# A change to a kernel

A Trainium2 kernel in Tile. Each change is traced through the code before it is run; then its result is given, and at the end why.

## The inputs

From the reference program:

~~~python
D_MODEL = 1024
BATCH = 1
SEQ = 256
DEPTH = 1
N_HEADS_A = 8
N_KV_HEADS_A = 2
HEAD_DIM_A = 64
IDX_HEADS = 8
IDX_DIM = 64
TOPK_MAX = 256
Q_BLOCK = 128
CONV_CH = 512
CONV_WIDTH = 31
N_MEM = 256
MEM_HEADS = 4
MEM_HEAD_DIM = 128
N_BRANCHES = 3
N_GROUPS = 4
EXPERTS_PER_GROUP = 8
N_EXPERTS = N_GROUPS * EXPERTS_PER_GROUP
TOP_K_INNER = 2
D_FF_EXPERT = 256
ROPE_THETA = 10000.0
EPS = 1e-6
SPLIT_SIZES = (
    N_HEADS_A * HEAD_DIM_A,
    N_KV_HEADS_A * HEAD_DIM_A,
    N_KV_HEADS_A * HEAD_DIM_A,
    IDX_HEADS * IDX_DIM,
    IDX_DIM,
    IDX_HEADS,
    2 * CONV_CH,
    MEM_HEADS * MEM_HEAD_DIM,
    N_BRANCHES * D_MODEL,
)
IN_COLS = sum(SPLIT_SIZES)
DEPTH_2 = 2
HEAD_DIM = 64
MIX_WIDTH = D_MODEL
ATT_Q_HEADS = (MIX_WIDTH // 2) // HEAD_DIM
ATT_KV_HEADS = 2
ATT_GROUP = ATT_Q_HEADS // ATT_KV_HEADS
ATT_WIDTH = ATT_Q_HEADS * HEAD_DIM
ATT_KV_WIDTH = ATT_KV_HEADS * HEAD_DIM
WINDOW = 128
BLOCK = 128
RWKV_HEADS = (MIX_WIDTH // 4) // HEAD_DIM
N_MOD = 9
def setup_inputs(seed=0):
    out = dict(first_inputs(seed))
    for name, value in second_inputs(seed + 1).items():
        if name != "x":
            out[name + "_2"] = value
    return out
def setup_inputs(seed=0):
    import zlib
    import numpy as np
    out = dict(_drawn_inputs(seed))
    spreads = {}
    factors = {'b_gate': 8.0,
     'ln_b': 4.933,
     'g_mem': 3.443,
     'g_qm': 8.0,
     'g_km': 3.572,
     'b_re': 8.0,
     'att_q_gain_2': 7.604,
     'att_k_gain_2': 7.569,
     'att_sinks_2': 12.271,
     'rwkv_w_w2_2': 8.0,
     'rwkv_a0_2': 3.63,
     'rwkv_a_w2_2': 4.054,
     'rwkv_k_k_2': 2.67,
     'rwkv_gn_w_2': 3.482,
     'rwkv_gn_b_2': 21.868}
    for name, (base, spread) in spreads.items():
        noise = np.random.default_rng([zlib.crc32(name.encode()), seed]).standard_normal(out[name].shape)
        drawn = base * np.exp(spread * noise) if base else spread * noise
        out[name] = __import__('jax').numpy.asarray(drawn.astype(out[name].dtype))
    for name, factor in factors.items():
        out[name] = (out[name] * factor).astype(out[name].dtype)
    return out
~~~

## The kernel

This version passes the check below. Parts that the changes do not touch are left out, as marked.

~~~python
import math
from contextlib import ExitStack, contextmanager
import numpy as np
import concourse.bacc as bacc
import concourse.bass as bass
import concourse.tile as tile
from concourse import mybir
from concourse.bass_utils import run_bass_kernel_spmd
F32 = mybir.dt.float32
F32R = mybir.dt.float32r
I32 = mybir.dt.int32
AF = mybir.ActivationFunctionType
ALU = mybir.AluOpType
AX = mybir.AxisListType
PSUM = bass.MemoryType.PSUM
P = 128
D = 1024
KT = D // P
S = 256
NT = S // P
DFF = 2816
FT = DFF // P
EPS = 1e-6
GN_EPS = 64e-5
NEG = -1e30
GONE = -3e38
CAP = 32
CHUNK = 2048
BEHIND = 2000
TAPS = 1000
AHEAD = 300
B1P = 4
MXP = 1
NX = 4
LEAD = 2
AM = 1
ADA = 5
AP = (0, 2)
MEM_SCALE = 128 ** -0.5
def _offsets(spec):
    off, at = {}, 0
    for name, n in spec:
        off[name] = (at, n)
        at += n
    return off, at
PV_SPEC = [("ident", 128), ("ones", 1), ("g_mix", 8), ("g_mem", 8), ("g_ffn", 8), ("b_gate", 24), ("conv_w", 124), ("conv_b", 4),
           ("ln_g", 4), ("ln_b", 4), ("c", 8)]
for _l in range(2):
    PV_SPEC += [(f"b_ada{_l}", 72), (f"g_ffn1{_l}", 8), (f"g_mix{_l}", 8), (f"g_ffn2{_l}", 8),
                (f"conv_w{_l}", 6), (f"mu{_l}", 8), (f"a0{_l}", 2), (f"k_k{_l}", 2), (f"k_a{_l}", 2),
                (f"r_k{_l}", 2), (f"gn_w{_l}", 2), (f"gn_b{_l}", 2)]
PV_OFF, PV_N = _offsets(PV_SPEC)
BV_SPEC = [("g_qa", 64), ("g_k3", 192), ("g_qm", 128), ("g_km", 128), ("b_r", 36)]
for _l in range(2):
    BV_SPEC += [(f"sinks{_l}", 8), (f"q_gain{_l}", 64), (f"k_gain{_l}", 64)]
BV_OFF, BV_N = _offsets(BV_SPEC)
CS_SPEC = [("rope", 256), ("bias", 512), ("tri", 256), ("blk", 128),
           ("iota", 32)]
CS_OFF, CS_N = _offsets(CS_SPEC)
def _constants():
    c = np.zeros((P, CS_N), np.float32)
    def put(name, a):
        o, n = CS_OFF[name]
        c[:, o : o + n] = np.asarray(a, np.float32).reshape(P, n)
    p = np.arange(P)
    inv = np.float32(10000.0) ** (-np.arange(32, dtype=np.float32) / np.float32(32))
    ang = np.arange(S, dtype=np.float32)[:, None] * inv[None, :].astype(np.float32)
    cs, sn = np.cos(ang), np.sin(ang)
    rope = np.concatenate([cs, cs, -sn, sn], axis=1).reshape(NT, P, 128).transpose(1, 0, 2)
    put("rope", rope)
    causal = np.where(p[None, :] <= p[:, None], 0.0, NEG)
    prev = np.where(p[None, :] > p[:, None], 0.0, NEG)
    put("bias", np.concatenate([np.zeros((P, P)), causal, prev, causal], axis=1))
    strict = (p[:, None] < p[None, :]).astype(np.float32)
    incl = (p[:, None] <= p[None, :]).astype(np.float32)
    put("tri", np.concatenate([strict, incl], axis=1))
    put("blk", (p[:, None] // 64 == p[None, :] // 64))
    put("iota", np.broadcast_to(np.arange(32), (P, 32)))
    return c
def _level_masks():
    p = np.arange(P)
    lv = []
    for l in range(7):
        s, t = p[:, None] >> l, p[None, :] >> l
        lv.append(((s >> 1) == (t >> 1)) & (s % 2 == 0) & (t % 2 == 1))
    return np.concatenate(lv, axis=1).astype(np.float32)
class Stream:
    def __init__(self, K, name):
        self.K, self.ap, self.at, self.live = K, K.aps[name], 0, None
    def raw(self):
        n = self.ap.shape[-1]
        t = self.K.wraw.tile([P, CHUNK], F32, tag="w", name=f"w{self.K.uid()}")
        self.K.nc.sync.dma_start(t[:, :n], self.ap[self.at])
        self.at += 1
        return t
    def split(self):
        n = self.ap.shape[-1]
        w = self.raw()
        out = []
        half = n // 2
        self.K.fill(1)
        for i in range(2):
            out.append(self.K.split(w[:, i * half : (i + 1) * half], half))
        return out
    def tiles(self):
        while True:
            for hi, lo in self.split():
                for j in range(hi.shape[-1] // P):
                    yield hi[:, j * P : (j + 1) * P], lo[:, j * P : (j + 1) * P]
class Kern:
    def __init__(self, ctx, tc, aps):
        self.ctx, self.tc, self.nc, self.aps = ctx, tc, tc.nc, aps
        self.n = 0
        self.filler = None
        self.px, self.bank = "", "pb"
        self.pool_split, self.nsplit = 0, 0
        self.bufs = {"sq": 2, "nt": 2, "adap": 1, "pa": 3, "pb": 1}
        nc = self.nc
        pool = lambda name, bufs, **k: ctx.enter_context(tc.tile_pool(name=name, bufs=bufs, **k))
        self.const = pool("const", 1)
        self.wraw = pool("wraw", 5)
        self.wsp = pool("wsp", 3)
        self.xp = pool("xp", 1)
        self.hp = pool("hp", 2)
        self.small = pool("small", 3)
        self.pmm = pool("pmm", 3, space=PSUM)
        self.paux = pool("paux", 4, space=PSUM)
        cs = self.const.tile([P, CS_N], F32, name="cs")
        pv = self.const.tile([P, PV_N], F32, name="pv")
        bv = self.const.tile([P, BV_N], F32, name="bv")
        nc.scalar.dma_start(pv, aps["pv"])
        nc.scalar.dma_start(cs, aps["cs"])
        nc.scalar.dma_start(bv, aps["bv"])
        self.cs_t, self.pv_t, self.bv_t = cs, pv, bv
        self.ident = self.PV("ident")
        self.ones = self.PV("ones")
        self.mod = [self.const.tile([P, 72], F32, name=f"mod{l}") for l in range(2)]
        self.ada_s = [Stream(self, f"w_ada{l}") for l in range(2)]
        self.mhalf = self.const.tile([P, 8], F32, name="mhalf")
        nc.gpsimd.memset(self.mhalf, -0.5)
    def uid(self):
        self.n += 1
        return self.n
    def C(self, name):
        o, n = CS_OFF[name]
        return self.cs_t[:, o : o + n]
    def PV(self, name):
        o, n = PV_OFF[name]
        return self.pv_t[:, o : o + n]
    def BV(self, name):
        o, n = BV_OFF[name]
        return self.bv_t[:, o : o + n]
    @contextmanager
    def on(self, name, bank):
        old = self.px, self.bank
        self.px, self.bank = name, bank
        yield
        self.px, self.bank = old
    def T(self, pool, shape, tag, dt=F32):
        if tag in ("g1", "g2", "b4", "ca", "cyt", "cy") or pool is self.small:
            tag = self.px + tag
        kw = {"bufs": self.bufs[tag]} if tag in self.bufs else {}
        return pool.tile(shape, dt, tag=tag, name=f"{tag}{self.uid()}", **kw)
    def S(self, n, tag="sm"):
        return self.T(self.small, [P, n], f"{tag}{n}")
    def mm(self):
        return self.T(self.pmm, [P, 512], "mm")
    def aux(self):
        return self.T(self.paux, [P, 512], self.bank)
    def split(self, w, n):
        hi = self.T(self.wsp, [P, CHUNK // 2], "wh", F32R)
        lo = self.T(self.wsp, [P, CHUNK // 2], "wl", F32R)
        self.nc.scalar.activation(hi[:, :n], w, AF.Copy)
        self.nsplit += 1
        eng = self.nc.gpsimd if self.pool_split and self.nsplit % self.pool_split == 0 else self.nc.vector
        eng.tensor_tensor(lo[:, :n], w, hi[:, :n].bitcast(F32), op=ALU.subtract)
        return hi[:, :n], lo[:, :n]
    def mm3(self, out, a, b, start, stop):
        nc = self.nc
        nc.tensor.matmul(out, a[0], b[0], start=start, stop=False)
        nc.tensor.matmul(out, a[0], b[1], start=False, stop=False)
        nc.tensor.matmul(out, a[1], b[0], start=False, stop=stop)
    def X(self):
        hi, lo = self.T(self.xp, [P, KT, S], "xh", F32R), self.T(self.xp, [P, KT, S], "xl", F32R)
        return [hi[:, k, :] for k in range(KT)], [lo[:, k, :] for k in range(KT)], (hi, lo)
    def fm(self, tiles, n, kts, X, consume, lead=False):
        for i in range(0, n, 2):
            if lead and i == 0:
                ps = [self.mm()[:, :S], self.mm()[:, :S]]
                ws = [next(tiles) for _ in range(2 * kts)]
                order = [(j, kt) for kt in range(kts) for j in range(2)]
            else:
                both = self.mm()
                ps = [both[:, :S], both[:, S:]]
                ws = None
                order = [(j, kt) for j in range(2) for kt in range(kts)]
            for j, kt in order:
                w = ws[j * kts + kt] if ws else next(tiles)
                self.mm3(ps[j], w, (X[0][kt], X[1][kt]), kt == 0, kt == kts - 1)
            consume(i, ps)
    def fm_raw(self, tiles, n, kts, X, consume):
        for i in range(0, n, 2):
            ps = [self.T(self.paux, [P, 512], "pa") if i % 4 == 0 else self.mm() for _ in range(2)]
            ps = [p[:, : S + 2] for p in ps]
            ws = [next(tiles) for _ in range(2 * kts)] if i < LEAD else None
            order = [(j, kt) for kt in range(kts) for j in range(2)] if ws else [(j, kt) for j in range(2) for kt in range(kts)]
            for j, kt in order:
                w = ws[j * kts + kt] if ws else next(tiles)
                self.mm3(ps[j], w, (X[0][kt], X[1][kt]), kt == 0, kt == kts - 1)
            consume(i, ps)
    def tm(self, stream, n, X, nchunk=2):
        ps = [self.mm()[:, :n] for _ in range(NT)]
        kt = 0
        for c in range(nchunk):
            for hi, lo in stream.split():
                for j in range(KT // nchunk // 2):
                    for tt in range(NT):
                        s = slice(tt * P, tt * P + P)
                        self.mm3(ps[tt], (X[0][kt][:, s], X[1][kt][:, s]),
                                 (hi[:, j * n : (j + 1) * n], lo[:, j * n : (j + 1) * n]), kt == 0, kt == KT - 1)
                    kt += 1
        return ps
    def rstd(self, ssq, n, scale, eps):
        t = self.S(n)
        r = self.S(n)
        self.nc.vector.tensor_scalar(t, ssq, scale, eps, op0=ALU.mult, op1=ALU.add)
        self.nc.gpsimd.tensor_tensor(r, t, self.mhalf[:, :n], op=ALU.pow)
        return r
    def tok_bc(self, r):
        ps = self.aux()[:, :S]
        for tt in range(NT):
            self.nc.tensor.matmul(ps[:, tt * P : tt * P + P], r[:, tt : tt + 1].to_broadcast([P, P]), self.ident,
                                  start=True, stop=True)
        return ps
    def tok_rstd(self, src, kts, scale, eps):
        ssq = [self.aux()[:, :1], self.mm()[:, :1]]
        with self.tc.high_priority(AHEAD):
            for kt in range(kts):
                sq = self.T(self.xp, [P, S], "sq")
                self.nc.scalar.activation(sq, src[:, kt, :], AF.Square)
                for tt in range(NT):
                    self.nc.tensor.matmul(ssq[tt], sq[:, tt * P : tt * P + P], self.ones,
                                          start=kt == 0, stop=kt == kts - 1)
        t = self.S(NT)
# ... lines 245 to 249 left out
    def rms_stats(self, src, kts, scale, eps):
        return self.tok_bc(self.tok_rstd(src, kts, scale, eps))
    def scaled(self, sc, out, src, g, sh):
        nc = self.nc
        hi, lo = out
        with self.tc.high_priority(AHEAD):
            if sh is not None:
                s2 = sh.unsqueeze(2).to_broadcast([P, KT, 2])
                nc.scalar.copy(hi[:, :, S:], s2)
                nc.vector.tensor_sub(lo[:, :, S:], s2, hi[:, :, S:].bitcast(F32))
            for kt in range(KT):
                nc.scalar.activation(hi[:, kt, :S], src[:, kt, :], AF.Copy, scale=g[:, kt : kt + 1])
                nc.vector.scalar_tensor_tensor(lo[:, kt, :S], src[:, kt, :], g[:, kt : kt + 1], hi[:, kt, :S].bitcast(F32),
                                               op0=ALU.mult, op1=ALU.subtract)
        rb = self.T(sc, [P, S], "rb")
        nc.scalar.copy(rb, self.rms_stats(src, KT, 1.0 / D, EPS))
        return rb
    def norm(self, src, g, sh, X):
        nc = self.nc
        self.apply(src, g, sh, self.rms_stats(src, KT, 1.0 / D, EPS), X)
    def apply(self, src, g, sh, r, X):
        nc = self.nc
        for kt in range(KT):
            t = self.T(self.xp, [P, S], "nt")
            nc.vector.scalar_tensor_tensor(t, src[:, kt, :], g[:, kt : kt + 1], r, op0=ALU.mult, op1=ALU.mult)
            hi, lo = X[0][kt], X[1][kt]
            if sh is None:
                nc.scalar.activation(hi, t, AF.Copy)
                nc.vector.tensor_sub(lo, t, hi.bitcast(F32))
            else:
                s = sh[:, kt : kt + 1]
                nc.scalar.activation(hi, t, AF.Identity, bias=s, scale=1.0)
                nc.vector.scalar_tensor_tensor(lo, t, s, hi.bitcast(F32), op0=ALU.add, op1=ALU.subtract)
    def hilo(self, ps, hi, lo):
        self.nc.scalar.activation(hi, ps, AF.Copy)
        self.nc.vector.tensor_sub(lo, ps, hi.bitcast(F32))
# ... lines 286 to 300 left out
    def rope(self, pool, src, cos, sin, heads, out):
        nc = self.nc
        t = self.T(pool, [P, heads, 64], "g2" if heads > 4 else "g1")
        nc.vector.tensor_tensor(out, src, cos, op=ALU.mult)
        nc.vector.tensor_tensor(t[:, :, 0:32], src[:, :, 32:64], sin[:, :, 0:32], op=ALU.mult)
        nc.vector.tensor_tensor(t[:, :, 32:64], src[:, :, 0:32], sin[:, :, 32:64], op=ALU.mult)
        nc.vector.tensor_add(out, out, t)
    def head_rms(self, pool, ps, heads, hd, out):
        nc = self.nc
        n = heads * hd
        sq = self.T(pool, [P, n], "g2")
        nc.scalar.activation(sq, ps, AF.Square)
        ssq = self.S(heads)
        nc.vector.reduce_sum(ssq, sq.rearrange("p (h d) -> p h d", h=heads), axis=AX.X)
        r = self.rstd(ssq, heads, 1.0 / hd, EPS)
        nc.vector.tensor_tensor(out, ps.rearrange("p (h d) -> p h d", h=heads),
                                r.unsqueeze(2).to_broadcast([P, heads, hd]), op=ALU.mult)
    def tposes(self, srcs):
        ps = self.aux()
        for i, s in enumerate(srcs):
            self.nc.tensor.transpose(ps[:, i * P : i * P + P], s, self.ident)
        return ps
    def pipe(self, units):
        live = []
        for u in units:
            next(u)
            live.append(u)
            if len(live) > 1:
                next(live.pop(0), None)
        for u in live:
            next(u, None)
    def softmax(self, s, sm, nkt, pT, t):
        nc = self.nc
        rc = self.S(2, "rc")
        nc.vector.reciprocal(rc, sm)
        nc.gpsimd.tensor_tensor(s, s, rc.unsqueeze(2).to_broadcast([P, 2, nkt * P]), op=ALU.mult)
        yield
        tp = self.tposes([s[:, a, kt * P : kt * P + P] for kt in range(nkt) for a in range(2)])
        tp = tp.rearrange("p (k a b) -> p k a b", k=2, a=2)
        for kt in range(nkt):
            nc.scalar.copy(pT[kt][:, :, t, :], tp[:, kt])
    def attention(self, pool, qT, kb, vtok, bias, sink, out_hi, out_lo):
        nc = self.nc
        def unit(tt, t, pT):
            nkt = tt + 1
            nk = P * nkt
            ps = self.aux()[:, : 2 * nk].rearrange("p (a b) -> p a b", a=2)
            nc.tensor.matmul(ps, qT[:, t, tt * P : tt * P + P], kb[:, :, :nk], start=True, stop=True)
            s = self.T(pool, [P, 2, nk], "g2")
            nc.vector.scalar_tensor_tensor(s, ps, 0.125, bias[tt].unsqueeze(1).to_broadcast([P, 2, nk]),
                                           op0=ALU.mult, op1=ALU.add)
            mx = self.S(2, "mx")
            nc.vector.reduce_max(mx, s, axis=AX.X)
            if sink is not None:
                snk = sink.rearrange("p (a b) -> p b a", a=2)[:, t, :]
                nc.vector.tensor_tensor(mx, mx, snk, op=ALU.max)
            nmx = self.S(2, "nm")
            nc.vector.tensor_scalar_mul(nmx, mx, -1.0)
            sm = self.S(2, "es")
            for a in range(2):
                nc.scalar.activation(s[:, a, :], s[:, a, :], AF.Exp, bias=nmx[:, a : a + 1], scale=1.0,
                                     accum_out=sm[:, a : a + 1])
            if sink is not None:
                e = self.S(2, "se")
                nc.vector.tensor_add(e, snk, nmx)
                nc.scalar.activation(e, e, AF.Exp)
                nc.vector.tensor_add(sm, sm, e)
            yield from self.softmax(s, sm, nkt, pT, t)
            if t < 3:
                return
            po = self.aux()
            for kv in range(2):
                for kt in range(nkt):
                    nc.tensor.matmul(po[kv * 64 : kv * 64 + 64, :], vtok[:, kt, kv * 64 : kv * 64 + 64],
                                     pT[kt][:, kv].rearrange("p t q -> p (t q)"), start=kt == 0, stop=kt == nkt - 1)
            sl = slice(tt * P, tt * P + P)
            self.hilo(po.rearrange("p (t q) -> p t q", t=4), out_hi[:, :, sl], out_lo[:, :, sl])
        def units():
            for tt in range(NT):
                pT = [self.T(pool, [P, 2, 4, P], "b4") for _ in range(tt + 1)]
                for t in range(4):
                    yield unit(tt, t, pT)
        self.pipe(units())
    def block1(self):
        nc, aps = self.nc, self.aps
        with ExitStack() as es:
            self.bufs.update(dg1=3, dg2=3, db4=3, mg2=2, mb4=4, cg1=2, o8=4)
            sc = es.enter_context(self.tc.tile_pool(name="b1", bufs=1))
            o8 = lambda dt=F32: self.T(sc, [P, 2, 4, S], "o8", dt)
            xT = self.T(self.hp, [P, KT, S], "h")
            for q in range(2):
                nc.sync.dma_start(xT[:, 4 * q : 4 * q + 4, :], aps["xT"][:, 4 * q : 4 * q + 4, :])
            raw = [o8(F32R).rearrange("p a k s -> p (a k) s") for _ in range(2)]
            rb = self.scaled(sc, raw, xT, self.PV("g_mix"), None)
            raw = [[t[:, k, :] for k in range(KT)] for t in raw]
            X = self.X()
            self.apply(xT, self.PV("g_mix"), None, rb, X)
            self.ada_start()
            self.pool_split = B1P
            with self.on("c", "pb"):
                u = self.conv_glu(sc, raw, rb)
                mT = self.T(self.wraw, [P, KT, S], "w")
                nc.sync.dma_start(mT, aps["mT"])
                with self.tc.high_priority(-TAPS):
                    y = self.conv_taps(sc, u, self.T(self.hp, [P, KT, S], "h")[:, :4, :])
            with self.on("m", "pb"):
                hi, lo = (o8(F32R).rearrange("p a k s -> p (a k) s") for _ in range(2))
                M = [hi[:, k, :] for k in range(KT)], [lo[:, k, :] for k in range(KT)]
                with self.on("", "pb"):
                    self.norm(mT, self.PV("g_mem"), None, M)
            with self.on("d", "pa"):
                qiT, qaT, kba, kbi, va, wi = self.dsa_in(sc, X)
                oa = o8(F32R)
                bias = self.dsa_index(sc, qiT, kbi, wi)
                self.attention(sc, qaT, kba, va, bias, None, oa[:, 0], oa[:, 1])
            with self.on("m", "pb"):
                kmT, vm = self.memory_kv(sc, M)
                qmT = self.memory_q(sc, X)
            with self.on("c", "adap"):
                ob = o8(F32R)
                self.conv_norm(sc, y, ob)
            with self.on("m", "pb"):
                om = o8(F32R)
                self.memory_attention(sc, kmT, vm, qmT, om)
            self.pool_split = 0
            bg = self.half_vec(self.PV("b_gate"), 24)
            gm = o8().rearrange("p a k s -> p (a k) s")
            acc = self.T(self.hp, [P, KT, S], "h")
            gs, bs = Stream(self, "w_gt").tiles(), Stream(self, "w_br").tiles()
            def gate(b, dst):
                def f(i, ps):
                    for j in range(2):
                        col = b * KT + i + j
                        nc.scalar.activation(dst(i + j), ps[j], AF.Tanh, bias=bg[:, col : col + 1], scale=0.5)
                return f
            def mult(g, ps):
                nc.vector.scalar_tensor_tensor(g, g, 1.0, ps, op0=ALU.add, op1=ALU.mult)
            def branch_b(i, ps):
                for j in range(2):
                    mult(gm[:, i + j, :], ps[j])
            def branch_m(i, ps):
                for j in range(2):
                    mult(acc[:, i + j, :], ps[j])
                    nc.gpsimd.tensor_tensor(acc[:, i + j, :], acc[:, i + j, :], gm[:, i + j, :], op=ALU.add)
            self.fm(gs, KT, KT, X, gate(1, lambda n: gm[:, n, :]))
            self.fm(gs, KT, KT, X, gate(2, lambda n: acc[:, n, :]))
            self.fm(bs, KT, 4, self.rows(ob), branch_b)
            self.fm(bs, KT, 4, self.rows(om), branch_m)
            for p in range(0, KT, 2):
                th = [self.T(self.xp, [P, S], "nt") for _ in range(2)]
                def branch_a(i, ps):
                    for j in range(2):
                        mult(th[j], ps[j])
                        nc.vector.tensor_add(acc[:, p + j, :], acc[:, p + j, :], th[j])
                self.fm(gs, 2, KT, X, lambda i, ps: gate(0, lambda n: th[n % 2])(p, ps))
                self.fm(bs, 2, 4, self.rows(oa), branch_a)
            M = self.X()
            for n in range(KT):
                self.hilo(acc[:, n, :], M[0][n], M[1][n])
            def resid(i, ps):
                for j in range(2):
                    h = xT[:, i + j, :]
                    nc.vector.scalar_tensor_tensor(h, ps[j], 0.5, h, op0=ALU.mult, op1=ALU.add)
            self.fm(Stream(self, "w_o").tiles(), KT, KT, M, resid)
            return xT
    def dsa_in(self, sc, X):
# ... lines 467 to 475 left out
        wi = self.T(sc, [P, NT, 8], "wi")
        ps = self.tm(Stream(self, "w_ka"), 328, X)
        for tt in range(NT):
            sl = slice(tt * P, tt * P + P)
# ... lines 480 to 491 left out
        def heads_q(stream, norm):
# ... lines 493 to 509 left out
            return qT
        qiT = heads_q(Stream(self, "w_qi"), False)
        qaT = heads_q(Stream(self, "w_qa"), True)
        return qiT, qaT, kba, kbi, va, wi
    def dsa_index(self, sc, qiT, kbi, wi):
# ... lines 515 to 540 left out
    def half_vec(self, v, n):
        t = self.T(self.small, [P, n], f"hv{n}")
        self.nc.vector.tensor_scalar_mul(t, v, 0.5)
        return t
    def rows(self, o):
        return [o[:, 0, k, :] for k in range(4)], [o[:, 1, k, :] for k in range(4)]
    def mem_heads(self, sc, ps, tt, out, gain):
        nc = self.nc
        n = self.T(sc, [P, 4, P], "g2")
        self.head_rms(sc, ps, 4, P, n)
        if gain is not None:
            nc.gpsimd.tensor_tensor(n, n, gain.unsqueeze(1).to_broadcast([P, 4, P]), op=ALU.mult)
        tp = self.tposes([n[:, h, :] for h in range(4)])
        nc.scalar.copy(out[:, :, tt * P : tt * P + P], tp.rearrange("p (h q) -> p h q", h=4))
    def memory_kv(self, sc, M):
# ... lines 556 to 559 left out
        vt = self.T(sc, [P, NT, 512], "b4")
        ps = self.tm(Stream(self, "w_km"), 512, M)
        for tt in range(NT):
            self.mem_heads(sc, ps[tt], tt, kT, gg)
        ps = self.tm(Stream(self, "w_vm"), 512, M)
        for tt in range(NT):
            nc.scalar.copy(vt[:, tt, :], ps[tt])
        return kT, vt
    def memory_q(self, sc, X):
        ps = self.tm(Stream(self, "w_qm"), 512, X)
        qT = self.T(sc, [P, 4, S], "b4")
        for tt in range(NT):
            self.mem_heads(sc, ps[tt], tt, qT, None)
        return qT
    def memory_attention(self, sc, kT, vt, qT, o):
        nc = self.nc
        sca = MEM_SCALE
        def unit(h2, tt, pT):
            ps = self.aux().rearrange("p (a b) -> p a b", a=2)
            for a in range(2):
                h = 2 * h2 + a
                nc.tensor.matmul(ps[:, a, :], qT[:, h, tt * P : tt * P + P], kT[:, h, :], start=True, stop=True)
            mx, sm = self.S(2, "mx"), self.S(2, "es")
            nc.vector.reduce_max(mx, ps, axis=AX.X)
            nc.vector.tensor_scalar_mul(mx, mx, -sca)
            s = self.T(sc, [P, 2, S], "g2")
            for a in range(2):
                nc.scalar.activation(s[:, a, :], ps[:, a, :], AF.Exp, bias=mx[:, a : a + 1], scale=sca,
                                     accum_out=sm[:, a : a + 1])
            yield from self.softmax(s, sm, NT, pT, tt)
            if tt == 0:
                return
            po = self.aux().rearrange("p (a q) -> p a q", a=2)
            for a in range(2):
                h = 2 * h2 + a
                for kt in range(NT):
                    nc.tensor.matmul(po[:, a, :], vt[:, kt, h * P : h * P + P], pT[kt][:, a].rearrange("p t q -> p (t q)"),
                                     start=kt == 0, stop=kt == NT - 1)
            self.hilo(po, o[:, 0, 2 * h2 : 2 * h2 + 2, :], o[:, 1, 2 * h2 : 2 * h2 + 2, :])
        def units():
            for h2 in range(2):
                p = self.T(sc, [P, NT, 2, NT, P], "b4")
                for tt in range(NT):
                    yield unit(h2, tt, [p[:, kt] for kt in range(NT)])
        self.pipe(units())
    def conv_glu(self, sc, X, rb):
        nc = self.nc
        pad = 30
        u = self.T(sc, [P, 4, pad + S], "cu")
        nc.gpsimd.memset(u[:, :, :pad], 0.0)
        def glu(i, ps):
            t = self.T(self.xp, [P, S], "nt")
            a = u[:, i // 2, pad:]
            nc.vector.tensor_mul(t, ps[1], rb)
            nc.vector.tensor_mul(a, ps[0], rb)
            nc.scalar.activation(t, t, AF.Tanh, scale=0.5)
            nc.vector.scalar_tensor_tensor(a, t, 1.0, a, op0=ALU.add, op1=ALU.mult)
        self.fm(Stream(self, "w_cv").tiles(), 8, KT, X, glu, lead=True)
        return u
    def conv_taps(self, sc, u, y):
        nc = self.nc
        cw = self.PV("conv_w").rearrange("p (c j) -> p c j", c=4)
        for c in range(4):
            acc = y[:, c, :]
            if c in AP:
                nc.scalar.activation(acc, u[:, c, 0:S], AF.Copy, scale=cw[:, c, 0:1])
                for j in range(1, 31):
                    t = self.T(sc, [P, S], "g1")
                    if j % AM:
                        nc.scalar.activation(t, u[:, c, j : j + S], AF.Copy, scale=cw[:, c, j : j + 1])
                    else:
                        nc.gpsimd.tensor_tensor(t, u[:, c, j : j + S], cw[:, c, j : j + 1].to_broadcast([P, S]), op=ALU.mult)
                    nc.gpsimd.tensor_tensor(acc, acc, t, op=ALU.add)
            else:
                nc.vector.tensor_scalar(acc, u[:, c, 0:S], cw[:, c, 0:1], None, op0=ALU.mult)
                for j in range(1, 31):
                    nc.vector.scalar_tensor_tensor(acc, u[:, c, j : j + S], cw[:, c, j : j + 1], acc,
                                                   op0=ALU.mult, op1=ALU.add)
        return y
    def conv_norm(self, sc, y, o):
        nc = self.nc
        for c in range(4):
            nc.vector.tensor_scalar(y[:, c, :], y[:, c, :], 0.5, self.PV("conv_b")[:, c : c + 1], op0=ALU.mult, op1=ALU.add)
        mean = self.aux()[:, :S]
        for c in range(4):
            nc.tensor.matmul(mean, self.ones.to_broadcast([P, P]), y[:, c, :], start=c == 0, stop=c == 3)
        mb = self.T(sc, [P, S], "g1")
        nc.scalar.activation(mb, mean, AF.Copy, scale=1.0 / 512)
        nc.vector.tensor_sub(y, y, mb.unsqueeze(1).to_broadcast([P, 4, S]))
        r = self.rms_stats(y, 4, 1.0 / 512, EPS)
        hg = self.half_vec(self.PV("ln_g"), 4)
        hb = self.half_vec(self.PV("ln_b"), 4)
        for c in range(4):
            z = self.T(sc, [P, S], "g1")
            t = self.T(sc, [P, S], "g1")
            nc.vector.scalar_tensor_tensor(z, y[:, c, :], hg[:, c : c + 1], r, op0=ALU.mult, op1=ALU.mult)
            nc.scalar.activation(t, z, AF.Tanh, bias=hb[:, c : c + 1], scale=1.0)
            nc.scalar.activation(z, z, AF.Identity, bias=hb[:, c : c + 1], scale=1.0)
            nc.vector.scalar_tensor_tensor(z, t, 1.0, z, op0=ALU.add, op1=ALU.mult)
            self.hilo(z, o[:, 0, c, :], o[:, 1, c, :])
    def moe(self, h):
        with ExitStack() as es:
            self.bufs.update(g1=4, wx=NX)
            sc = es.enter_context(self.tc.tile_pool(name="moe", bufs=1))
            es.enter_context(self.on("", "pa"))
            self.experts(sc, h)
    def experts(self, sc, h):
            nc, aps = self.nc, self.aps
            seq = [0]
            def weights(stream):
                seq[0] += 1
                if seq[0] % (NX + 5) > NX or seq[0] % (NX + 5) == 0:
                    return stream.raw()
                t = self.T(sc, [P, CHUNK], "wx")
                nc.sync.dma_start(t, stream.ap[stream.at])
                stream.at += 1
                return t
            up, dn = Stream(self, "w_up"), Stream(self, "w_dn")
            loads = []
            for g in range(8):
# ... lines 680 to 682 left out
            def load():
                return ahead.pop(0) if ahead else weights(next(loads))
            gh = self.T(self.hp, [P, KT, S], "h")
            wr = self.T(sc, [P, KT, 36], "wr")
            nc.scalar.dma_start(wr, aps["w_r"].rearrange("p (k n) -> p k n", k=KT))
            i32 = self.C("iota")
            i32x = self.T(sc, [P, 32], "i32x")
# ... lines 690 to 693 left out
            iota = iota.rearrange("p a b -> p (a b)")
            g = self.PV("g_ffn")
            psl = [self.aux()[:, :36] for _ in range(NT)]
            with self.tc.high_priority(AHEAD):
                for kt in range(KT):
                    nc.scalar.activation(gh[:, kt, :], h[:, kt, :], AF.Copy, scale=g[:, kt : kt + 1])
# ... lines 700 to 702 left out
            L = self.T(sc, [P, NT, 36], "L")
# ... lines 704 to 712 left out
            def W(name, *shape):
                return self.T(sc, [P, NT, *shape], name)
            def bc(v, n):
                return v.unsqueeze(2).to_broadcast([P, NT, n])
            def first(v, n, tag):
                mx, eq, mn, oh = W(tag + "m", 1)[:, :, 0], W(tag + "e", n), W(tag + "n", 1)[:, :, 0], W(tag + "o", n)
                nc.vector.reduce_max(mx, v, axis=AX.X)
                nc.vector.tensor_tensor(eq, v, bc(mx, n), op=ALU.is_equal)
                nc.vector.scalar_tensor_tensor(eq, eq, -100.0, i32[:, :n].unsqueeze(1).to_broadcast([P, NT, n]),
                                               op0=ALU.mult, op1=ALU.add)
                nc.vector.tensor_reduce(mn, eq, axis=AX.X, op=ALU.min)
                nc.vector.tensor_tensor(oh, eq, bc(mn, n), op=ALU.is_equal)
                return mx, oh
# ... lines 726 to 755 left out
            nc.tensor.matmul(ps[:, 0:32], strict, M[:, 0, :], start=True, stop=True)
            nc.tensor.matmul(ps[:, 32:64], self.ones.to_broadcast([P, P]), M[:, 0, :], start=True, stop=False)
            nc.tensor.matmul(ps[:, 32:64], strict, M[:, 1, :], start=False, stop=True)
            nc.tensor.matmul(ps[:, 64:96], self.ones.to_broadcast([P, P]), M[:, 0, :], start=True, stop=False)
            nc.tensor.matmul(ps[:, 64:96], self.ones.to_broadcast([P, P]), M[:, 1, :], start=False, stop=True)
            over = self.T(sc, [P, 1], "over")
            nc.vector.reduce_max(over, ps[:, 64:96], axis=AX.X)
# ... lines 763 to 782 left out
            G = self.T(sc, [P, NT, 32 * CAP], "G", F32R)
            CW = self.T(sc, [P, NT, 32 * CAP], "CW")
            CT = self.T(sc, [P, 8, S], "CT")
# ... lines 786 to 808 left out
            for g in range(8):
                if g == 4:
# ... lines 811 to 816 left out
                    flag = nc.values_load(overi[0:1, 0:1], min_val=0, max_val=1)
                    with self.tc.If(flag > 0):
                        self.moe_dense(sc, h, x, acc, scr, M1, M2, w1, w2)
                ps = self.mm()
# ... lines 821 to 851 left out
    def moe_dense(self, sc, h, x, acc, scr, M1, M2, w1, w2):
        nc, aps = self.nc, self.aps
        r = self.rms_stats(h, KT, 1.0 / D, EPS)
        g = self.PV("g_ffn")
        for kt in range(KT):
            nc.vector.scalar_tensor_tensor(x[:, kt, :], h[:, kt, :], g[:, kt : kt + 1], r, op0=ALU.mult, op1=ALU.mult)
# ... lines 858 to 863 left out
        for e in range(32):
            g, j = divmod(e, 4)
            c = slice(j * 512, j * 512 + 512)
            for kt in range(KT):
                nc.sync.dma_start(scr[kt][:, :512], aps["w_up"][g * 8 + kt, :, c])
            for q in range(4):
                nc.sync.dma_start(scr[q][:, 512:], aps["w_dn"][g * 4 + q, :, c])
            hid = self.T(sc, [P, 2, S], "dh")
            for i in range(2):
# ... lines 873 to 891 left out
    def ada_start(self):
        nc = self.nc
        c = self.PV("c")
        t = self.S(8, "ca")
        nc.scalar.activation(t, c, AF.Tanh, scale=0.5)
        nc.vector.scalar_tensor_tensor(t, t, 1.0, c, op0=ALU.add, op1=ALU.mult)
        nc.vector.tensor_scalar_mul(t, t, 0.5)
        self.cact = self.const.tile([P, KT, 32], F32, name="cact")
        nc.vector.tensor_copy(self.cact, t.unsqueeze(2).to_broadcast([P, KT, 32]))
        self.filler = self.ada_steps(0, range(ADA))
    def fill(self, n):
        for _ in range(n):
            if self.filler is not None and next(self.filler, None) is None:
                self.filler = None
    def ada_steps(self, l, units, pool=None):
        halves = self.ada_halves(l, pool)
        for unit in units:
            yield from self.ada(l, unit, halves)
    def ada_halves(self, l, pool):
        st = self.ada_s[l]
        while True:
            if pool is None:
                w = st.raw()
            for i in range(2):
                if pool is None:
                    yield w[:, i * D : i * D + D]
                else:
                    t = self.T(pool, [P, D], "aw")
                    self.nc.sync.dma_start(t, st.ap[st.at][:, i * D : i * D + D])
                    yield t
            if pool is not None:
                st.at += 1
    def ada(self, l, unit, halves):
        nc = self.nc
# ... lines 926 to 938 left out
        nq = n // P
        with self.on("ada", "adap"):
            tp = self.tposes([sb[:, q * P : q * P + P] for q in range(nq)])
        dst = slice(unit * 16, unit * 16 + 4 * nq)
# ... lines 943 to 946 left out
    def M(self, l, i):
        return self.mod[l][:, 8 * i : 8 * i + 8]
    def gain(self, l, g, i):
        t = self.S(8, "gsc")
        self.nc.vector.scalar_tensor_tensor(t, self.M(l, i), 1.0, self.PV(g), op0=ALU.add, op1=ALU.mult)
        return t
    def ffn(self, l, h, f):
        nc = self.nc
        base = 0 if f == 1 else 6
        with ExitStack() as es:
            self.bufs.update(g1=6)
            sc = es.enter_context(self.tc.tile_pool(name=f"ffn{l}{f}", bufs=1))
            where = (self.xp, ("xh", "xl")) if (l, f) == (1, 1) else (sc, ("gxh", "gxl"))
            pool, tags = where
            raw = [self.T(pool, [P, KT, S + 2], t, F32R) for t in tags]
            rb = self.scaled(sc, raw, h, self.gain(l, f"g_ffn{f}{l}", base + 1), self.M(l, base))
            X = [[t[:, k, :] for k in range(KT)] for t in raw]
            gt = self.S(8, "gt")
# ... lines 965 to 967 left out
            def act(i, ps):
                n = i // 2
                s, u = self.T(sc, [P, S], "g1"), self.T(sc, [P, S], "g1")
                b = self.S(2, "fb")
                for j, t in enumerate((s, u)):
                    nc.vector.tensor_copy(b[:, j : j + 1], ps[j][:, S : S + 1])
                    nc.vector.tensor_mul(t, ps[j][:, :S], rb)
                nc.scalar.activation(s, s, AF.Silu, bias=b[:, 0:1], scale=1.0)
                nc.vector.scalar_tensor_tensor(u, u, b[:, 1:2], s, op0=ALU.add, op1=ALU.mult)
                self.hilo(u, hh[:, n, :], hl[:, n, :])
            self.fm_raw(Stream(self, f"w_f{f}i{l}").tiles(), 2 * FT, KT, X, act)
            def resid(i, ps):
                for j in range(2):
                    v = h[:, i + j, :]
                    nc.vector.scalar_tensor_tensor(v, ps[j], gt[:, i + j : i + j + 1], v, op0=ALU.mult, op1=ALU.add)
            H = [hh[:, k, :] for k in range(FT)], [hl[:, k, :] for k in range(FT)]
            self.fm(Stream(self, f"w_f{f}o{l}").tiles(), KT, FT, H, resid)
    def mixer(self, l, h):
        nc, aps = self.nc, self.aps
        with ExitStack() as es:
            self.bufs.update(g1=4, g2=3, rg1=4, rg2=13, rb4=4, ag2=2, ab4=3, cg1=3, rp=2)
            sc = es.enter_context(self.tc.tile_pool(name=f"mix{l}", bufs=1))
            X = self.X()
            self.norm(h, self.gain(l, f"g_mix{l}", 4), self.M(l, 3), X)
            gt = self.S(8, "gt")
            nc.vector.tensor_scalar_add(gt, self.M(l, 5), 1.0)
            mixw = self.T(self.wraw, [P, CHUNK], "w")[:, :1920]
            nc.sync.dma_start(mixw, aps[f"mixw{l}"])
            with self.on("r", "pa"):
                sh = [self.T(sc, [P, 2, S], "g2") for _ in range(4)]
            mu = self.PV(f"mu{l}")
            def shift(i, ps):
                p = self.T(sc, [P, 2, S + 1], "rp")
                nc.gpsimd.memset(p[:, :, 0:1], 0.0)
                for j in range(2):
                    n = i + j
                    nc.scalar.copy(p[:, j, 1:], ps[j])
                    d = self.T(sc, [P, S], "g1")
                    nc.vector.tensor_sub(d, p[:, j, 0:S], p[:, j, 1:])
                    nc.vector.scalar_tensor_tensor(sh[i // 2][:, j, :], d, mu[:, n : n + 1], p[:, j, 1:],
                                                   op0=ALU.mult, op1=ALU.add)
            self.fm(Stream(self, f"w_mr{l}").tiles(), 8, KT, X, shift, lead=True)
            self.pool_split = MXP
            Y = self.X()
            mark = self.tc.cur_priority
            rope_g = self.T(sc, [P, P], "gqk")
            for a in range(2):
                nc.gpsimd.tensor_tensor(rope_g[:, a * 64 : a * 64 + 64], self.BV(f"q_gain{l}"), self.BV(f"k_gain{l}"), op=ALU.mult)
            with self.on("a", "pb"):
                qT = self.T(sc, [P, 4, S], "b4")
            kb = self.T(sc, [P, 2, S], "kb")
            nc.gpsimd.memset(kb, 0.0)
            vt = self.T(sc, [P, NT, P], "vt")
            ps = self.tm(Stream(self, f"w_mk{l}"), 256, X)
            for tt in range(NT):
                sl = slice(tt * P, tt * P + P)
# ... lines 1024 to 1030 left out
                nc.scalar.copy(kb[64:128, 1, sl], tp[64:128, :P])
            ps = self.tm(Stream(self, f"w_mq{l}"), 512, X)
            for tt in range(NT):
                qn = self.T(sc, [P, 8, 64], "g2")
# ... lines 1035 to 1038 left out
            biases = self.C("bias")
            with self.on("a", "pb"):
                self.attention(sc, qT, kb, vt, [biases[:, P : 2 * P], biases[:, 2 * P :]], self.BV(f"sinks{l}"), Y[2][0][:, :4, :], Y[2][1][:, :4, :])
            u = self.T(sc, [P, 2, 2 + S], "cu")
            nc.gpsimd.memset(u[:, :, :2], 0.0)
            cg = []
            def conv_in(i, ps):
                if i < 4:
                    c = self.T(sc, [P, S], "g1")
                    nc.scalar.copy(c, ps[0])
                    nc.vector.tensor_mul(u[:, i // 2, 2:], c, ps[1])
                else:
                    for j in range(2):
                        b = self.T(sc, [P, S], f"cb{j}")
                        nc.scalar.copy(b, ps[j])
                        cg.append(b)
            self.fm(Stream(self, f"w_mc{l}").tiles(), 6, KT, X, conv_in)
            cw = self.PV(f"conv_w{l}").rearrange("p (c j) -> p c j", c=2)
            for c in range(2):
                y = self.T(sc, [P, S], "g1")
# ... lines 1059 to 1063 left out
            now = self.tc.cur_priority
            with self.tc.high_priority(now - mark), self.on("r", "pa"):
                self.rwkv(l, sc, sh, mixw, Y)
            def resid(i, ps):
                for j in range(2):
                    v = h[:, i + j, :]
                    nc.vector.scalar_tensor_tensor(v, ps[j], gt[:, i + j : i + j + 1], v, op0=ALU.mult, op1=ALU.add)
            self.pool_split = 0
            ws = Stream(self, f"w_mo{l}").tiles()
            for rows in ((6, 7, 0, 1, 2, 3), (4, 5)):
                self.fm(ws, KT, len(rows), [[y[k] for k in rows] for y in Y[:2]], resid)
    def rwkv(self, l, sc, sh, mixw, Y):
        nc = self.nc
        V = lambda name: self.PV(f"{name}{l}")
# ... lines 1078 to 1105 left out
        kah = self.half_vec(V("k_a"), 2)
        at = t2()
        gate = t2()
        for i in range(2):
            ps = self.aux()[:, :S]
            nc.tensor.matmul(ps, lora[:, 256 + i * P : 256 + i * P + P], wa, start=True, stop=True)
            nc.scalar.activation(at[:, i, :], ps, AF.Tanh, bias=ah[:, i : i + 1], scale=0.5)
            ps = self.aux()[:, :S]
            nc.tensor.matmul(ps, lora[:, 512 + i * P : 512 + i * P + P], gd, start=True, stop=True)
# ... lines 1115 to 1120 left out
        for i in range(2):
            nc.vector.tensor_scalar_mul(kk[:, i, :], k[:, i, :], V("k_k")[:, i : i + 1])
            m = self.T(sc, [P, S], "g1")
            nc.vector.tensor_scalar(m, at[:, i, :], -1.0, kah[:, i : i + 1], op0=ALU.add, op1=ALU.mult)
            nc.vector.scalar_tensor_tensor(kp[:, i, :], m, 1.0, k[:, i, :], op0=ALU.add, op1=ALU.mult)
            b = self.T(sc, [P, S], "g1")
# ... lines 1127 to 1143 left out
        for i in range(2):
            ps = self.aux()[:, :S]
            for tt in range(NT):
                w = krb[:, tt * S + i * P : tt * S + i * P + P]
                nc.tensor.matmul(ps[:, tt * P : tt * P + P], w, self.ident, start=True, stop=True)
            nc.vector.tensor_mul(kk[:, i, :], kk[:, i, :], ps)
            for a in range(2):
# ... lines 1151 to 1154 left out
            b = self.T(sc, [P, S], "g1")
            nc.vector.scalar_tensor_tensor(b, at[:, i, :], 1.0, kk[:, i, :], op0=ALU.add, op1=ALU.mult)
            nc.vector.scalar_tensor_tensor(bt_[:, i, :], b, 0.5, pinv[:, i, :], op0=ALU.mult, op1=ALU.mult)
        vt = t2()
# ... lines 1159 to 1164 left out
        AB, AK = [], []
# ... lines 1166 to 1176 left out
        YT = self.rwkv_inverse(sc, AB, lvl)
# ... lines 1178 to 1236 left out
    def rwkv_inverse(self, sc, AB, lvl):
        nc = self.nc
        ident4 = self.ident.unsqueeze(1).to_broadcast([P, 4, P])
        YT, Yv = [], []
        for tt in range(NT):
# ... lines 1242 to 1272 left out
def _tiles(w, order):
    return [w[:, n * P : (n + 1) * P].reshape(-1, P, P) for n in order]
def _pairs(w, order=None):
    t = _tiles(w, range(w.shape[1] // P) if order is None else order)
    return [x for n in t for x in n]
def _chunks(tiles):
    a = np.stack(tiles).reshape(-1, CHUNK // P, P, P)
    return np.ascontiguousarray(a.transpose(0, 2, 1, 3)).reshape(-1, P, CHUNK)
def _tokmajor(w, nchunk=2):
    k, n = w.shape
    a = w.reshape(nchunk, k // P // nchunk, P, n).transpose(0, 2, 1, 3)
    return np.ascontiguousarray(a).reshape(nchunk, P, -1)
def _heads(w):
    return w.reshape(w.shape[0], 2, 4, 64).transpose(0, 2, 1, 3).reshape(w.shape[0], 512)
def _headrows(w):
    return w.reshape(2, 4, 64, w.shape[1]).transpose(1, 0, 2, 3).reshape(512, w.shape[1])
def _feat(v):
    return np.asarray(v).reshape(-1, P).T
def _layout(inp):
    i = {k: np.asarray(v) for k, v in inp.items()}
    out = {"cs": _constants()}
    pv = np.zeros((P, PV_N), np.float32)
    bv = np.zeros((P, BV_N), np.float32)
    def put(a, off, name, v):
        o, n = off[name]
        a[: v.shape[0], o : o + n] = v
    put(pv, PV_OFF, "ident", np.eye(P))
    put(pv, PV_OFF, "ones", np.ones((P, 1)))
    def pvec(name, v):
        put(pv, PV_OFF, name, _feat(v))
    def bvec(name, v):
        put(bv, BV_OFF, name, np.broadcast_to(np.asarray(v).reshape(1, -1), (P, np.asarray(v).size)))
    for name in ("g_mix", "g_mem", "g_ffn", "b_gate", "conv_b", "ln_g", "ln_b"):
        pvec(name, i[name][0])
    cw = i["conv_w"][0].reshape(31, 4, P).transpose(2, 1, 0).reshape(P, 124)
    put(pv, PV_OFF, "conv_w", cw)
    bvec("b_r", np.concatenate([i["b_rg"][0], i["b_re"][0]]))
    pvec("c", i["c_2"][0])
# ... lines 1311 to 1314 left out
    for l in range(2):
        for a, b in (("b_ada", "b_ada_2"), ("g_ffn1", "g_ffn1_2"), ("g_mix", "g_mix_2"), ("g_ffn2", "g_ffn2_2"),
                     ("a0", "rwkv_a0_2"), ("k_k", "rwkv_k_k_2"), ("k_a", "rwkv_k_a_2"),
                     ("gn_w", "rwkv_gn_w_2"), ("gn_b", "rwkv_gn_b_2")):
            pvec(f"{a}{l}", i[b][l])
        pvec(f"r_k{l}", i["rwkv_r_k_2"][l].reshape(-1))
        pvec(f"mu{l}", i["rwkv_mu_2"][l])
        put(pv, PV_OFF, f"conv_w{l}", i["conv_w_2"][l].reshape(3, 2, P).transpose(2, 1, 0).reshape(P, 6))
        bvec(f"sinks{l}", i["att_sinks_2"][l])
        bvec(f"q_gain{l}", i["att_q_gain_2"][l])
        bvec(f"k_gain{l}", i["att_k_gain_2"][l])
    out["pv"], out["bv"] = pv, bv
    out["xT"] = np.ascontiguousarray(i["x"][0].T.reshape(KT, P, S).transpose(1, 0, 2))
    out["mT"] = np.ascontiguousarray(i["mem"][0].T.reshape(KT, P, S).transpose(1, 0, 2))
# ... lines 1329 to 1336 left out
    out["w_vm"] = _tokmajor(kv[:, 512:])
    out["w_cv"] = _chunks(_pairs(cv, [0, 4, 1, 5, 2, 6, 3, 7]))
    out["w_gt"] = _chunks(_pairs(gt, [*range(KT, 3 * KT), *range(KT)]))
    out["w_br"] = _chunks(_pairs(i["w_br_b"][0]) + _pairs(i["w_br_m"][0]) + _pairs(_headrows(i["w_br_a"][0])))
# ... lines 1341 to 1347 left out
    for l in range(2):
# ... lines 1349 to 1356 left out
        m = i["w_mix_in_2"][l]
        at, rw, cv = np.split(m, [768, 1792], axis=1)
        out[f"w_mr{l}"] = _chunks(_pairs(rw))
        out[f"w_mq{l}"] = _tokmajor(_heads(at[:, :512]))
        out[f"w_mk{l}"] = _tokmajor(at[:, 512:])
        out[f"w_mc{l}"] = _chunks(_pairs(cv, [2, 4, 3, 5, 0, 1]))
        mo = i["w_mix_out_2"][l]
# ... lines 1364 to 1372 left out
def _program(ctx, tc, aps, out):
    K = Kern(ctx, tc, aps)
# ... lines 1375 to 1377 left out
    K.filler = None
    K.moe(h)
    aw = ctx.enter_context(tc.tile_pool(name="aw", bufs=2))
    with tc.high_priority(-BEHIND):
        for _ in K.ada_steps(0, range(ADA, 5), aw):
            pass
        for _ in K.ada_steps(1, range(5), aw):
            pass
    for l in range(2):
        K.ffn(l, h, 1)
        K.mixer(l, h)
        K.ffn(l, h, 2)
    nc.sync.dma_start(out, h)
def kernel(**inputs):
    arrays = _layout(inputs)
    nc = bacc.Bacc("TRN2", target_bir_lowering=False, num_devices=1)
    aps = {}
    for name, a in arrays.items():
        aps[name] = nc.dram_tensor(f"in_{name}", a.shape, F32, kind="ExternalInput").ap()
    out = nc.dram_tensor("out", (P, KT, S), F32, kind="ExternalOutput").ap()
    with tile.TileContext(nc, schedule_with_timeline_sim=True) as tc:
        with ExitStack() as ctx:
            _program(ctx, tc, aps, out)
    r = run_bass_kernel_spmd(nc, [{f"in_{k}": v for k, v in arrays.items()}], core_ids=[0])
    y = r.results[0]["out"]
    return np.ascontiguousarray(y.transpose(1, 0, 2).reshape(D, S).T).reshape(1, S, D)
~~~

## The check

Each version is built for the chip and then run in the instruction-level simulator with its race detector on. The run must end, and the outputs must be finite and agree with the reference within bounds. A version can fail by a data race, a semaphore race, a deadlock, NaN or inf, wrong values, a read of memory that it has not written, or a refusal by the build. The simulator fills memory that was never written with NaN and refuses most reads of bytes that still belong to an earlier tile. Tile gives a tile its slot at its first write; tiles of one tag take their slots in the order in which the code first writes them, while other ready work may be reordered; a deadlock over slots is found when the kernel is built.

## Change 1, to the kernel above

~~~diff
--- before.py
+++ after.py
@@ -35,6 +35,7 @@
 LEAD = 2
 AM = 1
 ADA = 5
+LATE = 0
 AP = (0, 2)
 MEM_SCALE = 128 ** -0.5
 def _offsets(spec):
@@ -43,13 +44,14 @@
         off[name] = (at, n)
         at += n
     return off, at
-PV_SPEC = [("ident", 128), ("ones", 1), ("g_mix", 8), ("g_mem", 8), ("g_ffn", 8), ("b_gate", 24), ("conv_w", 124), ("conv_b", 4),
+PV_SPEC = [("ones", 1), ("g_mix", 8), ("ident", 128), ("g_mem", 8), ("g_ffn", 8), ("b_gate", 24), ("conv_w", 124), ("conv_b", 4),
            ("ln_g", 4), ("ln_b", 4), ("c", 8)]
 for _l in range(2):
     PV_SPEC += [(f"b_ada{_l}", 72), (f"g_ffn1{_l}", 8), (f"g_mix{_l}", 8), (f"g_ffn2{_l}", 8),
                 (f"conv_w{_l}", 6), (f"mu{_l}", 8), (f"a0{_l}", 2), (f"k_k{_l}", 2), (f"k_a{_l}", 2),
                 (f"r_k{_l}", 2), (f"gn_w{_l}", 2), (f"gn_b{_l}", 2)]
 PV_OFF, PV_N = _offsets(PV_SPEC)
+PV0 = 9
 BV_SPEC = [("g_qa", 64), ("g_k3", 192), ("g_qm", 128), ("g_km", 128), ("b_r", 36)]
 for _l in range(2):
     BV_SPEC += [(f"sinks{_l}", 8), (f"q_gain{_l}", 64), (f"k_gain{_l}", 64)]
@@ -85,12 +87,15 @@
         lv.append(((s >> 1) == (t >> 1)) & (s % 2 == 0) & (t % 2 == 1))
     return np.concatenate(lv, axis=1).astype(np.float32)
 class Stream:
-    def __init__(self, K, name):
+    def __init__(self, K, name, parts=1):
+        self.parts = parts
         self.K, self.ap, self.at, self.live = K, K.aps[name], 0, None
     def raw(self):
         n = self.ap.shape[-1]
         t = self.K.wraw.tile([P, CHUNK], F32, tag="w", name=f"w{self.K.uid()}")
-        self.K.nc.sync.dma_start(t[:, :n], self.ap[self.at])
+        for c in range(0, n, n // self.parts):
+            self.K.nc.sync.dma_start(t[:, c : c + n // self.parts], self.ap[self.at][:, c : c + n // self.parts])
+        self.parts = 1
         self.at += 1
         return t
     def split(self):
@@ -128,9 +133,7 @@
         cs = self.const.tile([P, CS_N], F32, name="cs")
         pv = self.const.tile([P, PV_N], F32, name="pv")
         bv = self.const.tile([P, BV_N], F32, name="bv")
-        nc.scalar.dma_start(pv, aps["pv"])
-        nc.scalar.dma_start(cs, aps["cs"])
-        nc.scalar.dma_start(bv, aps["bv"])
+        nc.scalar.dma_start(pv[:, :PV0], aps["pv"][:, :PV0])
         self.cs_t, self.pv_t, self.bv_t = cs, pv, bv
         self.ident = self.PV("ident")
         self.ones = self.PV("ones")
@@ -390,6 +393,10 @@
             xT = self.T(self.hp, [P, KT, S], "h")
             for q in range(2):
                 nc.sync.dma_start(xT[:, 4 * q : 4 * q + 4, :], aps["xT"][:, 4 * q : 4 * q + 4, :])
+            with self.tc.high_priority(-LATE):
+                nc.scalar.dma_start(self.pv_t[:, PV0:], aps["pv"][:, PV0:])
+                nc.scalar.dma_start(self.cs_t, aps["cs"])
+                nc.scalar.dma_start(self.bv_t, aps["bv"])
             raw = [o8(F32R).rearrange("p a k s -> p (a k) s") for _ in range(2)]
             rb = self.scaled(sc, raw, xT, self.PV("g_mix"), None)
             raw = [[t[:, k, :] for k in range(KT)] for t in raw]
@@ -614,7 +621,7 @@
             nc.vector.tensor_mul(a, ps[0], rb)
             nc.scalar.activation(t, t, AF.Tanh, scale=0.5)
             nc.vector.scalar_tensor_tensor(a, t, 1.0, a, op0=ALU.add, op1=ALU.mult)
-        self.fm(Stream(self, "w_cv").tiles(), 8, KT, X, glu, lead=True)
+        self.fm(Stream(self, "w_cv", 2).tiles(), 8, KT, X, glu, lead=True)
         return u
     def conv_taps(self, sc, u, y):
         nc = self.nc
~~~

### Trace

1. The hunks in order.
 - (a) `LATE = 0`, a new constant.
 - (b) `PV_SPEC` now starts `ones`, `g_mix`, `ident`, `g_mem`; `PV0 = 9`.
 - (c) `Stream` takes `parts`, and `raw` loads its `w` tile (pool `wraw`, 5 slots) by a loop of column DMAs.
 - (d) `__init__` loads only `pv[:, :PV0]`; the loads of `cs` and `bv` are gone from there.
 - (e) `block1`, after the two `xT` loads, issues `pv_t[:, PV0:]`, `cs_t` and `bv_t` on the scalar queue inside `high_priority(-LATE)`.
 - (f) `conv_glu` builds its stream with `parts=2`.
 - No PSUM bank, tile shape or explicit semaphore changes.

2. Offsets of (b). Does 9 cut the table where the names say?
 - Before: ident 0..127, ones 128, g_mix 129..136, g_mem from 137.
 - After: ones 0, g_mix 1..8, ident 9..136, g_mem from 137 again. Every later entry keeps its place and `PV_N` is unchanged.
 - The first DMA covers columns 0..8, exactly ones and g_mix. The second covers 9..PV_N-1. Together they write every column once, with no overlap.
 - The host side writes through `put(pv, PV_OFF, "ident", np.eye(P))` and `pvec`, both using `PV_OFF`, so the DRAM image moves with the tile. The printed kernel reads go through `self.PV(name)`. Parts of `_layout` are left out, but each printed writer goes by name.

3. Alignment of the moved operands. `ident` now starts 36 bytes into the tile's row and g_mix starts at byte 4. Is a matmul or transpose operand at 36 bytes legal? The Trainium skill's SBUF page puts the rule at a multiple of the element size, 4 for fp32, and 36 and 4 both satisfy it. The dimension-0 step is still one row of the tile. `self.ones` at byte 0 is legal too. The small load moves 36 bytes per partition, below the efficient DMA size, which costs speed and not correctness.

4. Who reads `pv`, `cs` or `bv` between the shortened load in `__init__` and the rest in `block1`?
 - In `__init__`, `self.ident = self.PV("ident")` and `self.ones = ...` only form views. `mod` tiles and `Stream` objects emit nothing, and `mhalf` is a memset of its own tile.
 - In `block1`, before the new lines there are only `bufs.update`, the pool, the `xT` tile and its two DMAs.
 - `_program` has three lines left out between `Kern(...)` and `K.filler = None`; `K.moe(h)` needs the `h` that `block1` returns, but those lines cannot be checked.

5. First readers after the new lines.
 - `scaled(sc, raw, xT, self.PV("g_mix"), None)` reads columns 1..8 per `g[:, kt : kt + 1]`: kt=0 reads column 1, kt=4 column 5, kt=7 column 8. All are covered by the first DMA.
 - `tok_rstd` reads `self.ones`, column 0, also covered.
 - `tok_bc` reads `self.ident`, columns 9..136, written by the second DMA, traced earlier in the program.
 - `ada_start` reads `self.PV("c")`, in the tail as well. `conv_taps` reads `conv_w`, `norm` reads `g_mem`, later `dsa_in` and attention read `bv` and `cs`. All are traced after the three DMAs.
 - Could `high_priority(AHEAD)` in `scaled` lift a reader above the load it needs? Priority picks among ready work. The read of bytes written by the DMA is a recorded dependency, so the matmul on `ident` cannot be placed before its writer. The accesses not dependent on it touch disjoint columns 0..8.

6. `with self.tc.high_priority(-LATE)` with `LATE = 0` passes 0. Can a zero offset break anything? The same call already runs with negative constants (`-TAPS`, `-BEHIND`) and computed ones (`now - mark`). Whatever priority results, it shifts scheduling preference and removes no dependency, so correctness does not rest on it.

7. Deadlock on the scalar queue. The three DMAs are issued by ACT, beside the activations of `scaled`. The `rb` copy waits for `tok_bc`, which waits for the tail load. That load writes a slot in `const` that `pv` already holds since its first DMA. `cs` and `bv` take their own slots now instead of earlier, from pool `const`, under their own variable names. None waits for any release: nothing ran through those slots before. `const` is an outer pool, and `cact` is likewise allocated from it while `b1` is open. So no DMA waits on anything that `rb` produces, and the queue has no cycle.

8. Loop of (c), with parts=2 and `_chunks` giving n=2048: step 1024.
 - First `raw` of `w_cv`: c=0 moves 0..1023, c=1024 moves 1024..2047. `self.parts` is changed to 1 only after the loop, so both widths are 1024.
 - The second call has parts=1: one trip, c=0, width 2048. The middle and last chunks are the same. `w_cv` holds 64 tiles in 4 chunks of 16, and `at` rises by one per call, so 4 loads.
 - Every other stream has parts=1, for example `w_ka` with n = 4*328 = 1312: one trip of 1312, the same bytes as before. The ada streams go through the same path.
 - `self.ap[self.at][:, c : ...]` is 2-D slicing of a 2-D view, the form `ada_halves` already prints.

9. Does the reader of a two-DMA tile wait for both? `split` takes `w[:, 0:1024]` then `w[:, 1024:2048]`; each half matches one DMA. The two completions may come in any order, as the Trainium skill's DMA page says that DMAs are not ordered among themselves, but each reader waits on the DMA that wrote its bytes. For slot reuse, the first DMA takes the `w` slot after the previous tile's release, and the second is a write to that same tile, whose slot is by then granted. The release follows all accessors. `xT` is filled by two DMAs in the same manner. No order between tiles of tag `w` changes: both parts sit within one tile.

10. Space and values. No tile is added, so SBUF does not grow. The same numbers reach every operand, and no arithmetic is changed.

11. Weighing. The riskiest new access is the `ident` read in `tok_bc`, soon after its now later load. It is closed by `nc.scalar.dma_start(self.pv_t[:, PV0:], aps["pv"][:, PV0:])`, traced before `scaled`, with `PV0 = 9` equal to the start of `ident`. What remains is the unseen lines of `_program` and builder handling of the zero offset. The forecast is that the version should pass.

Verdict before the run: it passes the check (chance of passing: 95 in 100).

### Result

The version passed the check.

## Why change 1 passed

A near version read memory that it had not written, or went out of bounds:

~~~text
RuntimeError: Attempt to read data for sbuf tensor pv_80 (id: 7) accessed memory that's uninitialized
~~~

From that version to this one:

~~~diff
--- before.py
+++ after.py
@@ -394,4 +394,8 @@
             for q in range(2):
                 nc.sync.dma_start(xT[:, 4 * q : 4 * q + 4, :], aps["xT"][:, 4 * q : 4 * q + 4, :])
+            with self.tc.high_priority(-LATE):
+                nc.scalar.dma_start(self.pv_t[:, PV0:], aps["pv"][:, PV0:])
+                nc.scalar.dma_start(self.cs_t, aps["cs"])
+                nc.scalar.dma_start(self.bv_t, aps["bv"])
             raw = [o8(F32R).rearrange("p a k s -> p (a k) s") for _ in range(2)]
             rb = self.scaled(sc, raw, xT, self.PV("g_mix"), None)
@@ -399,8 +403,4 @@
             X = self.X()
             self.apply(xT, self.PV("g_mix"), None, rb, X)
-            with self.tc.high_priority(-LATE):
-                nc.scalar.dma_start(self.pv_t[:, PV0:], aps["pv"][:, PV0:])
-                nc.scalar.dma_start(self.cs_t, aps["cs"])
-                nc.scalar.dma_start(self.bv_t, aps["bv"])
             self.ada_start()
             self.pool_split = B1P
~~~

The change leaves only columns 0 to 8 of `pv` loaded in `__init__`: `ones` at 0 and `g_mix` at 1 to 8. The easiest place to break is `scaled`. Its gain reads and the `self.ones` matmuls in `tok_rstd` fit in those nine columns, but it ends with `nc.scalar.copy(rb, self.rms_stats(src, KT, 1.0 / D, EPS))`, and `tok_bc` inside that reads `self.ident`, now columns 9 to 136. The line that keeps it right is `nc.scalar.dma_start(self.pv_t[:, PV0:], aps["pv"][:, PV0:])`, traced before `rb = self.scaled(...)`.

The near version issued that load after `scaled` and `apply`. Its message names the tensor, "sbuf tensor pv_80 ... uninitialized", but not the reader. The likely reader is the `tok_bc` matmul with `self.ident`, as every earlier printed read of `pv` stays in columns 0 to 8.

The deciding rule is that Tile tracks dependencies from the order in which accesses are traced. A write traced after its reader gives that reader nothing to wait for, and with `LATE = 0`, or any other priority, it could not be repaired. With the load traced first, the read depends on it. The uninitialized-read refusal comes from the check and the message, and no skill page decides the case.

On a chip. No chip run of this version is shown, and a pass in the simulator leaves that open.

The trace in hindsight. The forecast was right. Step 5 decided it: it separated the reads inside columns 0 to 8 from the `ident` read in `tok_bc`, and found the tail load traced ahead of it. Step 11 named that same access as the riskiest, and the near version failed on the `pv` tile when exactly that order was reversed. Recounted: `ident` 9 to 136, `g_mem` from 137, a 36-byte start, and 64 `w_cv` tiles in 4 chunks with pieces of 1024 columns all hold. One side remark in step 8 is too wide: `w_ada1` is read only through the pool branch of `ada_halves`, which issues its own DMA and never calls `raw`, so only `w_ada0` takes the changed path; the verdict does not rest on it. The pass settles, for the simulator, the doubts about the left-out lines of `_program` and about `high_priority` with a zero offset; step 2 had also rested in part on left-out lines of `_layout`.

To carry over. When a constant table's load is split and part of it is moved later, list each column range read through helpers such as `rms_stats`, and check that its DMA is traced before the first such call, not merely before the table's next visible use.
